# A change to a kernel

A Trainium2 kernel in raw Bass. Each change is traced through the code before it is run; then its result is given, and at the end why.

## The inputs

From the reference program:

~~~python
D_MODEL = 1024
BATCH = 1
SEQ = 256
DEPTH = 2
N_MIXERS = 2
N_A = (DEPTH + 1) // 2
N_B = DEPTH // 2
EPS = 1e-6
A_HEADS = 4
A_DQK = D_MODEL // 8
A_DV = D_MODEL // 4
A_CHUNK = 64
A_TOK = 2 * A_HEADS * A_DQK + 2 * A_HEADS * A_DV + 2 * A_HEADS
B_HEADS = 16
B_KV_HEADS = 2
B_GROUP = B_HEADS // B_KV_HEADS
B_HD = D_MODEL // 16
B_WINDOW = 128
B_BLOCK = 128
B_TOK = (B_HEADS + 2 * B_KV_HEADS) * B_HD
ROT_DIM = B_HD // 4
ROPE_THETA = 500000.0
N_MEM = 256
M_HEADS = 4
M_HD = D_MODEL // 8
M_Q = M_HEADS * M_HD
A_IN = A_TOK + M_Q
B_IN = B_TOK + M_Q
A_OUT = A_HEADS * A_DV + M_Q
B_OUT = B_HEADS * B_HD + M_Q
D_FF = 256 * ((8 * D_MODEL // 3 + 255) // 256)
DEPTH_2 = 1
CHUNK = 64
SSD_EXPAND = 2
SSD_INNER = SSD_EXPAND * D_MODEL
SSD_HEAD_DIM = 64
SSD_HEADS = SSD_INNER // SSD_HEAD_DIM
SSD_GROUPS = 4
SSD_HPG = SSD_HEADS // SSD_GROUPS
SSD_STATE = 128
SSD_CONV = 4
SSD_XBC = SSD_INNER + 2 * SSD_GROUPS * SSD_STATE
SCONV_DIM = D_MODEL
SCONV_K = 3
def setup_inputs(seed=0):
    out = dict(first_inputs(seed))
    for name, value in second_inputs(seed + 1).items():
        if name != "x":
            out[name + "_2"] = value
    return out
def setup_inputs(seed=0):
    import zlib
    import numpy as np
    out = dict(_drawn_inputs(seed))
    spreads = {}
    factors = {'mem_norm_g': 8.0,
     'ffn2_norm_g': 2.892,
     'xa_q_norm_g': 8.0,
     'xa_k_norm_g': 8.0,
     'a_h_norm_g': 3.782,
     'b_q_norm_g': 8.0,
     'b_k_norm_g': 8.0,
     'b_sinks': 200.0,
     'ssd_conv_b_2': 30.692,
     'norm_mix_w_2': 3.495,
     'd_skip_2': 57.0,
     'ssd_norm_w_2': 41.845,
     'norm_ffn_w_2': 5.353}
    for name, (base, spread) in spreads.items():
        noise = np.random.default_rng([zlib.crc32(name.encode()), seed]).standard_normal(out[name].shape)
        drawn = base * np.exp(spread * noise) if base else spread * noise
        out[name] = __import__('jax').numpy.asarray(drawn.astype(out[name].dtype))
    for name, factor in factors.items():
        out[name] = (out[name] * factor).astype(out[name].dtype)
    return out
~~~

## The kernel

This version passes the check below. Parts that the changes do not touch are left out, as marked.

~~~python
from contextlib import ExitStack
import concourse.bass as bass
import numpy as np
from concourse import mybir
F32 = mybir.dt.float32
F32R = mybir.dt.float32r
I32 = mybir.dt.int32
ALU = mybir.AluOpType
ACT = mybir.ActivationFunctionType
AXX = mybir.AxisListType.X
P = 128
T = 256
D = 1024
# ... lines 14 to 16 left out
RING = 3
UNIT = 2048
EPS = 1e-6
# ... lines 20 to 25 left out
SETS = {"lnexp": "natural_log_exp_and_others", "silu": "silu_and_others", "exp": "exp_and_others"}
# ... lines 27 to 34 left out
    def at(self, step):
        return self.known[step] if self.known else 1
def plan_units():
    first, opens = {}, []
    def add(name, pattern):
        first[name] = len(opens)
        opens.extend(c == "g" for c in pattern)
# ... lines 42 to 64 left out
def build(nc, a, out, known=None):
    U, OPENS = plan_units()
    NU = len(OPENS)
    fills = [sum(OPENS[v] for v in range(u + 1) if v % RING == u % RING) for u in range(NU)]
    counts = {e: Count((known or {}).get(e)) for e in ("vec", "act", "pe", "pool", "root")}
    vec, act_, pe_, pool_, root_ = (counts[e] for e in ("vec", "act", "pe", "pool", "root"))
    with ExitStack() as ctx:
        def sb(name, shape, dt=F32):
            return ctx.enter_context(nc.sbuf_tensor(name, shape, dt))
        def sem(name):
            return ctx.enter_context(nc.semaphore(name))
        w_raw = sb("w_raw", [P, RING, UNIT])
        w_hi = sb("w_hi", [P, RING, UNIT], F32R)
        w_lo = sb("w_lo", [P, RING, UNIT], F32R)
# ... lines 79 to 81 left out
        y_hi = sb("y_hi", [P, 16, T], F32R)
        y_lo = sb("y_lo", [P, 16, T], F32R)
        rstd = sb("rstd", [P, T])
        r2 = sb("r2", [P, T])
        norms = sb("norms", [P, 12])
        ssq, rn_v, rn_y, rn_t, rcol = norms[:, 0:4], norms[:, 4:6], norms[:, 6:8], norms[:, 8:10], norms[:, 10:12]
        ident = sb("ident", [P, P])
        ones = sb("ones", [P, P])
        cols = sb("cols", [P, 3, P])
# ... lines 91 to 103 left out
        small = sb("small", [P, 64])
# ... lines 105 to 107 left out
        ps = ctx.enter_context(nc.psum_tensor("ps", [P, 8, 512], F32))
        STAT = 7
# ... lines 110 to 113 left out
        rows = tiles(KB(44, 1.5), P)
        pos = KB(39, 1).bitcast(I32)
        sq_out = tiles(KB(0, 8), D)
        gate_s, h_s = tiles(KB(8, 2)), tiles(KB(10, 2))
        memin = tiles(KB(24, 8), D)
        fin_gain, x_gain, yout = KB(12, 4), tiles(KB(16, 8), D), tiles(KB(24, 8), D)
        w_landed = [sem(f"w_landed{s}") for s in range(RING)]
        w_rounded = sem("w_rounded")
        w_split = sem("w_split")
        w_used = sem("w_used")
# ... lines 124 to 130 stand in the diff
        fin_loaded = sem("fin_loaded")
        x_new = sem("x_new")
        xh_ready, xl_ready = sem("xh_ready"), sem("xl_ready")
        squared, stat_done = sem("squared"), sem("stat_done")
        rs_vec, rs_act = sem("rs_vec"), sem("rs_act")
        ffn_gu, ffn_silu, ffn_h, ffn_ht, ffn_hh, ffn_hl = (sem(n) for n in ("ffn_gu", "ffn_silu", "ffn_h", "ffn_ht", "ffn_hh", "ffn_hl"))
        vec_done, act_done, pe_done, pool_done = (sem(n) for n in ("vec_done", "act_done", "pe_done", "pool_done"))
        def g_src(w, c):
            v = w.rearrange("(k p) c -> p k c", p=P)[:, :, bass.ds(c, 256)]
            return v[:, 0:4], v[:, 4:8]
# ... lines 141 to 143 left out
        FFNS = [(a["ffn1_w_in"][0], a["ffn1_w_in"][0], FF, a["ffn1_w_out"][0]), (a["ffn2_w_in"][0], a["ffn2_w_in"][0], FF, a["ffn2_w_out"][0]),
                (a["ffn1_w_in"][1], a["ffn1_w_in"][1], FF, a["ffn1_w_out"][1]), (a["ffn2_w_in"][1], a["ffn2_w_in"][1], FF, a["ffn2_w_out"][1]),
                (a["w_gate_2"][0], a["w_up_2"][0], 0, a["w_down_2"][0])]
        def gu_src(f, half, i):
            gate, up, at, _ = FFNS[f]
# ... lines 149 to 153 left out
        vec_rows = []
# ... lines 155 to 172 left out
        vector("b_q", a["b_q_norm_g"], 1)
        vector("b_k", a["b_k_norm_g"], 1)
        vector(tuple(f"sconv_w{k}" for k in range(3)), m128(a["sconv_w_2"][0]), 24)
# ... lines 176 to 182 stand in the diff
        PHASES = [("mem", "mem", None), ("ffn0", "ffn0", None), ("mixa", "mix0", 0.5), ("ffn1", "ffn1", 1.0),
                  ("ffn2", "ffn2", 0.5), ("mixb", "mix1", 0.5), ("ffn3", "ffn3", 1.0), ("ssd", "ssd", 0.5),
                  ("ffn4", "ffn4", 0.5),
                  ("final", "final", 1.0)]
        MIXES = [p[0] for p in PHASES if not p[0].startswith("ffn")]
# ... lines 188 to 200 stand in the diff
            return (4 + (U[{"ssd": "dt"}.get(name, name)] + 2) % RING, STAT)[k // 2 % 2]
        def block_of(n, k):
            return ps[:, turn_bank(n, k), (k % 2) * T:(k % 2) * T + T]
        def normed_of(n):
            return (xg_hi, xg_lo) if n else (y_hi, y_lo)
        nth = {int(p[0][3:]): k for k, p in enumerate(q for q in PHASES if q[0].startswith("ffn"))}
# ... lines 207 to 274 left out
        def bank(u):
            return 4 + u % RING
        def wide(ap, n=2):
            return ap.unsqueeze(1).broadcast_to([ap.shape[0], n, ap.shape[1]])
# ... lines 279 to 288 stand in the diff
                    sp.wait_ge(w_split, u - RING + 1 + 6 * i)
                raw = w_raw[:, u % RING, :]
                for j, part in enumerate(src):
                    if split_cols:
# ... lines 293 to 299 stand in the diff
                    for half in range(2):
                        load(v + half, gu_src(f, half, i), n, split_cols=True)
                gate_up(u, 0)
                for i in (1, 2):
                    gate_up(u + 3 * i - 1, i)
                    load(u + 3 * i + 1, down_src(f, i - 1))
                if f == 4:
                    sp.dma_start(fin_gain, a["final_norm_w_2"].partition_broadcast(P)).then_inc(fin_loaded, 16)
                with sp.Fori(0, (NI - 3) // 2) as n:
                    for j in range(2):
                        i, v = 3 + j, u + 8 + 3 * j
                        gate_up(v, 2 * n + i, n)
# ... lines 312 to 318 stand in the diff
                for j in range(2):
                    sp.dma_start(gate_bias[:, j:j + 1], a["a_gate_b"][0][4 * j:4 * j + 4].unsqueeze(1)).then_inc(loaded, 16)
                for dst, src in ((dt_bias, a["dt_bias_2"]), (a_log, a["a_log_2"])):
                    sp.dma_start(dst, src[0].unsqueeze(1)).then_inc(loaded, 16)
                for dst, src in ((sinks[:, :], a["b_sinks"]), (d_all, a["d_skip_2"]), (pos, a["positions"])):
                    sp.dma_start(dst, src[0].partition_broadcast(P)).then_inc(loaded, 16)
# ... lines 325 to 331 stand in the diff
            def mixa():
                for j, c in enumerate([A_GATES] + [256 * k for k in range(12)][:4] + [D + 256 * k for k in range(4)]
                                      + [A_TOK, A_TOK + 256] + [2 * D + 256 * k for k in range(4)]):
                    load(U["mixa"] + j, g_src(a["a_w_in"][0], c))
                for j in range(6):
                    load(U["mixa_out"] + j, d_src(a["a_w_out"][0], 256 * j))
# ... lines 338 to 342 left out
            def ssd():
# ... lines 344 to 364 left out
                for j in range(4):
                    load(U["sproj"] + j, g_src(a["w_sconv_proj_2"][0], 256 * j))
                for j in range(4):
                    load(U["w_o"] + j, d_src(a["w_o_2"][0], 256 * j))
            for name, _, _ in PHASES:
                if name.startswith("ffn"):
# ... lines 371 to 384 stand in the diff
            pool.memset(rows[:, :, :], 0.0).then_inc(pool_done, pool_("rows 0"))
            pool.memset(ones[:, :], 1.0).then_inc(pool_done, pool_("ones"))
            pool.memset(ident[:, :], 0.0).then_inc(pool_done, pool_("ident 0"))
            pool.wait_ge(pool_done, pool_.at("ident 0"))
            pool.affine_select(out=ident[:, :], in_=ident[:, :], compare_op=ALU.not_equal, fill=1.0, base=0,
                               pattern=[[-1, P]], channel_multiplier=1).then_inc(pool_done, pool_("ident"))
            def fill(dst, name, steps):
                pool.memset(dst, 0.0).then_inc(pool_done, pool_(name + " 0"))
                for j, (view, value, base, pattern, compare) in enumerate(steps):
                    pool.wait_ge(pool_done, pool_.at(f"{name} {j}"))
# ... lines 395 to 431 left out
            def ssd():
                def squares(i):
                    pool.wait_ge(act_done, act_.at(f"S zsq {i}"))
                    if i < 4:
                        pool.wait_ge(pool_done, pool_.at(f"S s {(7, 15, 15, 23)[i]}"))
# ... lines 437 to 439 left out
                    pool.tensor_tensor(s_zsq[:, i % 4], z[:, 0], z[:, 1], ALU.add).then_inc(pool_done, pool_(f"S zsq {i}"))
# ... lines 441 to 443 left out
                    for i in {14: (0,), 15: (1,), 18: (2, 3), 21: (4, 5), 22: (6, 7)}.get(c, ()):
                        squares(i)
# ... lines 446 to 461 stand in the diff
                for k in range(4 * half_, 4 * half_ + 4):
                    act.wait_ge(turned, 2 * n + half_ + 1)
# ... lines 464 to 470 stand in the diff
                    act.wait_ge(x_new, 4 * (n - 2) + tt + 3)
                act.activation(sq_out[:, tt], (x if n else memin)[:, tt], ACT.Square, accum_out=ssq[:, tt:tt + 1]).then_inc(squared, 1)
            def norm(n, gain, u):
                round_(u + 1)
                high(n, gain, 0)
                round_(u + 2)
# ... lines 477 to 486 stand in the diff
                act.activation(y, y, ACT.Exp, scale=-0.5).then_inc(rs_act, 1)
            def ffn(f, n, gain):
                u = U[f"ffn{f}"]
                if f:
                    norm(n, gain, u)
# ... lines 492 to 537 left out
                    step(u + 8 + 6 * (bodies - 1), NI - 2, 1)
                    step(u + 11 + 6 * (bodies - 1), NI - 1, 0)
            def mem(n, gain):
# ... lines 541 to 559 stand in the diff
                for j in range(2):
                    evacuated(u + j)
                    q = xq[:, 2 * j:2 * j + 2]
                    act.activation(xsq[:, 2 * j:2 * j + 2], q, ACT.Square).then_inc(act_done, act_(f"{tag} xsq {j}"))
                    act.activation(q, q, ACT.Identity, scale=gain_qk[:, layer:layer + 1]).then_inc(act_done, act_(f"{tag} xq {j}"))
            def mem_exps(tag, p):
                act.wait_ge(vec_done, vec.at(f"{tag} m -max"))
                for h in range(4):
                    for tt in range(2):
                        c = 2 * h + tt
                        act.activation(p[:, c], ps[:, h, tt * T:tt * T + T], ACT.Exp, scale=m_r[:, c:c + 1], bias=m_stat[:, c:c + 1],
                                       accum_out=m_sum[:, c:c + 1]).then_inc(act_done, act_(f"{tag} m exp {c}"))
# ... lines 572 to 580 left out
            def mixa(n, gain):
# ... lines 582 to 625 left out
                def tanh(j):
                    evacuated(u + 11 + j)
                    act.activation(a_o[:, 2 * j:2 * j + 2], a_o[:, 2 * j:2 * j + 2], ACT.Tanh,
                                   scale=0.5).then_inc(act_done, act_(f"A tanh {j}"))
                def high(j):
                    act.wait_ge(vec_done, vec.at(f"A y {j}"))
                    act.activation(y_hi[:, 2 * j:2 * j + 2], a_h[:, 2 * j:2 * j + 2], ACT.Copy).then_inc(act_done, act_(f"A hi {j}"))
# ... lines 633 to 648 left out
            def mixb(n, gain):
# ... lines 650 to 681 left out
                def exps(b):
                    act.wait_ge(vec_done, vec.at(f"B sink {b}"))
                    for h in range(4 * b, 4 * b + 4):
                        for blk, (lo, hi) in enumerate(BLOCKS):
                            s = b_s[:, h % 8, lo:hi]
                            act.activation(s, s, ACT.Exp, scale=b_r[:, blk, h:h + 1], bias=b_stat[:, 1, h, blk:blk + 1],
                                           accum_out=b_stat[:, 2, h, blk:blk + 1]).then_inc(act_done, act_(f"B exp {h} {blk}"))
# ... lines 689 to 713 left out
            def ssd(n, gain):
# ... lines 715 to 729 left out
                def tap(c, at):
                    q = 2 * (c % 2)
                    evacuated(U["bc"] + at)
                    for t in range(2):
                        act.activation(s_cv[:, q + t], s_in[:, q + t], ACT.Identity, scale=col("conv_w3", conv_tile(c) + t),
                                       bias=col("conv_b", conv_tile(c) + t)).then_inc(act_done, act_(f"S tap {c} {t}"))
# ... lines 736 to 744 left out
                def exps(j):
                    use("exp")
                    for h in range(4 * j, 4 * j + 4):
                        if h % 2 == 0:
                            act.wait_ge(vec_done, vec.at(f"S seg {h}"))
                            for i in (h, h + 1):
                                act.activation(s_e[:, i % 6, P:2 * P], half(i % 4 // 2, i)[:, P:], ACT.Exp,
                                               bias=bias_col[:, 64 + i:65 + i]).then_inc(act_done, act_(f"S e {i} 1"))
# ... lines 753 to 794 left out
                for j in range(4):
# ... lines 796 to 802 left out
                    for t in range(2):
                        act.activation(tiles(sc_v[:, q])[:, t], tiles(sc_prod[:, q])[:, t], ACT.Identity,
                                       scale=col("sconv_w2", 2 * j + t)).then_inc(act_done, act_(f"S stap {j} {t}"))
                conv_high(3)
                for j in range(4):
                    round_(U["sproj"] + j + 2)
                    act.wait_ge(vec_done, vec.at(f"S merged {j}"))
                    act.activation(xg_hi[:, 2 * j:2 * j + 2], s_merged[:, 2 * j:2 * j + 2], ACT.Copy).then_inc(act_done, act_(f"S mhi {j}"))
                for j in range(3):
                    round_(U["w_o"] + j + 2)
            def branch_gate(g, name, j):
                evacuated(U[name] + j)
                act.activation(g, g, ACT.Tanh, scale=0.5).then_inc(act_done, act_(f"S {name} {j}"))
            def z_square(i):
                act.wait_ge(vec_done, vec.at(f"S yz {i}"))
                act.activation(s_z[i], s_x[:, 2 * i:2 * i + 2], ACT.Square).then_inc(act_done, act_(f"S zsq {i}"))
            def high_tiles(ks):
# ... lines 820 to 826 stand in the diff
                    ffn(int(name[3:]), n, gain)
# ... lines 828 to 842 stand in the diff
            def split(u, i=0):
                if isinstance(i, int) and u + 6 * i >= NU:
                    return
                s = u % RING
# ... lines 847 to 852 stand in the diff
                    dve.wait_ge(xh_ready, 8 * n + (k | 1) + 1)
                    dve.scalar_tensor_tensor(out=xl[:, k], in0=block_of(n, k), scalar=col(gain, k),
                                             in1=xh[:, k].bitcast(F32), op0=ALU.mult,
                                             op1=ALU.subtract).then_inc(xl_ready, 1)
            def add(n, factor, u, j):
                tt, h = quarters(n)[j]
                xc = x[:, tt, 512 * h:512 * h + 512]
                if j < 3:
                    dve.wait_ge(acc_ready, 3 * (n - 2) + j + 1)
                else:
                    dve.wait_ge(w_used, u)
                dve.scalar_tensor_tensor(out=xc, in0=quarter(tt, h), scalar=factor, in1=xc,
                                         op0=ALU.mult, op1=ALU.add).then_inc(x_new, 1)
            def norm(n, gain, factor, u):
# ... lines 867 to 873 left out
            def root(*args, **kw):
                for _ in root_steps(*args, **kw):
                    pass
            def root_steps(result, stat, v, y, t, scale, eps=EPS, name=None):
# ... lines 878 to 886 left out
                dve.wait_ge(rs_vec, 4 * k + 2)
                dve.scalar_tensor_tensor(out=t, in0=t, scalar=-0.5, in1=v, op0=ALU.mult,
                                         op1=ALU.mult).then_inc(rs_vec, 1)
                yield
                dve.wait_ge(rs_vec, 4 * k + 3)
                dve.scalar_tensor_tensor(out=result, in0=t, scalar=1.5, in1=y, op0=ALU.add,
                                         op1=ALU.mult).then_inc(rs_vec, 1)
                dve.wait_ge(rs_vec, 4 * k + 4)
            def token_root(n):
                dve.wait_ge(squared, 2 * n + 2)
# ... lines 897 to 902 stand in the diff
            def evac(dst, u, i=0, scale=1.0, r=None):
                dve.wait_ge(w_used, u + 1 + 6 * i)
                dve.scalar_tensor_tensor(out=dst, in0=tiles(ps[:, bank(u), :]), scalar=scale, in1=wide(rstd[:, :] if r is None else r),
                                         op0=ALU.mult, op1=ALU.mult).then_inc(drained[u % RING], 1)
            def ffn(f, n, gain, factor):
# ... lines 908 to 951 left out
                if peel:
                    step(u + 8 + 6 * (bodies - 1), NI - 2, 1)
# ... lines 954 to 977 stand in the diff
                r = KB(48, 4)
                dve.wait_ge(vec_done, vec.at("M ksum"))
# ... lines 980 to 990 left out
            def rope_angles():
# ... lines 992 to 997 left out
                for j, shift in ((1, 0.0), (0, 0.25)):
# ... lines 999 to 1008 left out
                    src = ang
                    for k, c in enumerate((c1, c2, c3)):
# ... lines 1011 to 1013 left out
                        src = rope[:, j]
# ... lines 1015 to 1039 left out
            def mixa(n, gain, factor):
# ... lines 1041 to 1061 left out
                one = ones[0:4, 0:1].broadcast_to([4, T])
# ... lines 1063 to 1155 left out
                        dve.tensor_tensor(b_s[:, h % 8], ps[:, BANK["S", h], 0:384], window[:, :], ALU.add).then_inc(vec_done, vec(f"B s {h}"))
# ... lines 1157 to 1426 left out
            def low_a(j):
                dve.wait_ge(act_done, act_.at(f"A hi {j}"))
                dve.tensor_tensor(y_lo[:, 2 * j:2 * j + 2], a_h[:, 2 * j:2 * j + 2], y_hi[:, 2 * j:2 * j + 2].bitcast(F32),
                                  ALU.subtract).then_inc(vec_done, vec(f"A lo {j}"))
# ... lines 1431 to 1437 left out
            dve.memset(pair_rows[:, :], 0.0).then_inc(vec_done, vec("pair_rows 0"))
            dve.wait_ge(vec_done, vec.at("pair_rows 0"))
# ... lines 1440 to 1446 stand in the diff
                    ffn(int(name[3:]), n, gain, factor)
                elif name != "final":
# ... lines 1449 to 1475 stand in the diff
            def block_passes(dst, wsl, w_at, xh, xl, start, stop, inc=None):
                s = wsl
                hi, lo = w_hi[:, s, w_at:w_at + P], w_lo[:, s, w_at:w_at + P]
                pe.matmul(dst, hi, xh, start=start, stop=False, skip_group_check=True)
# ... lines 1480 to 1502 stand in the diff
                    if ready and n == 0:
                        ready(k)
                    last = block_passes(ps[:, b, n * T:n * T + T], s, k * 256 + off, xh[:, kt0 + k],
                                        xl[:, kt0 + k], opens and n == 0 and k == 0, k == 7)
                last.then_inc(w_used, 1)
            def gate_up(u, half_, it=0, norm=None, first=None):
                s = u % RING
                pe.wait_ge(w_split, u + 1 + 6 * it)
                for tt in range(2):
                    if first is not None:
                        pe.wait_ge(ffn_h, first + tt)
                    for k in range(4):
# ... lines 1515 to 1517 left out
                        tok = slice(tt * P, tt * P + P)
# ... lines 1519 to 1521 left out
                    if norm is not None and norm > 1 and half_ == 0 and tt == 0:
                        turn(norm, 2)
                        turn(norm, 3)
                last.then_inc(w_used, 1)
            def d_unit(u, it=0, Y=None, y0=0, start=False, norm=None, hidden=None):
                s = u % RING
                yh, yl = Y or (y_hi, y_lo)
# ... lines 1529 to 1534 stand in the diff
                    if norm is not None and j < 3:
                        last.then_inc(acc_ready, 1)
                    if norm is not None and norm < len(PHASES) - 1 and j in (1, 2):
                        turn(norm, j - 1)
                    if hidden and j == 1:
                        hidden()
                last.then_inc(w_used, 1)
            def turn(n, j):
                tt, h = QUARTERS[j]
                if n > 1:
                    pe.wait_ge(x_new, 4 * (n - 2) + j + 1)
                for k in range(4 * h, 4 * h + 4):
                    last = pe.transpose(block_of(n, k)[:, tt * P:tt * P + P], (x if n else memin)[:, tt, k * P:k * P + P], ident[:, :])
                if tt:
                    last.then_inc(turned, 1)
            def token_row(n):
                pe.wait_ge(rs_vec, root_.at(f"norm {n}") + 3)
                for tt in range(2):
                    last = pe.matmul(ps[:, STAT, tt * P:tt * P + P], rcol[:, tt:tt + 1].broadcast_to([P, P]), ident[:, :], start=True, stop=True)
                last.then_inc(stat_done, 1)
            def ffn(f, n):
# ... lines 1556 to 1583 left out
                        gate_up(u + 8 + 3 * j, 0, b)
                        gate_up(u + 9 + 3 * j, 1, b)
                        down(u + 10 + 3 * j, 2 * b + 2 + j, j, b, hidden=lambda: hidden(2 * b + 3 + j))
# ... lines 1587 to 1604 stand in the diff
                    last = pe.matmul(ps[:, h // 2, (h % 2) * T:(h % 2) * T + T], ones[:, :], tiles(KB(40, 4))[:, h],
                                     start=True, stop=True)
                last.then_inc(pe_done, pe_("M ksum"))
                g_unit(u + 3, X=(y_hi, y_lo))
# ... lines 1609 to 1832 left out
            def ssd(n):
# ... lines 1834 to 1898 left out
                for j in range(4):
                    k = U["aproj"] + 2 * j
                    pe.wait_ge(vec_done, vec.at("S lo 7"))
                    g_unit(k, X=(y_hi, y_lo))
                    pe.wait_ge(vec_done, vec.at("S lo 15"))
                    g_unit(k + 1, X=(y_hi, y_lo), kt0=8, into=k, opens=False)
                for j in range(12):
                    g_unit(U["sconv"] + j)
                for j in range(4):
                    g_unit(U["sproj"] + j, X=(y_hi, y_lo), ready=lambda k: pe.wait_ge(vec_done, vec.at(f"S slo {k // 2}")))
                for j in range(4):
# ... lines 1910 to 1921 stand in the diff
                    ffn(int(name[3:]), n)
                elif name != "final":
                    {"mem": mem, "mixa": mixa, "mixb": mixb, "ssd": ssd}[name](n)
# ... lines 1925 to 1930 left out
def kernel(**inputs):
# ... lines 1932 to 1940 left out
    _, marks = program(None)
    nc, _ = program(marks)
    return run_bass_kernel_spmd(nc, [arrays], core_ids=[0]).results[0]["out_0_dram"]
~~~

## The check

Each version is built for the chip and then run in the instruction-level simulator with its race detector on. The run must end, and the outputs must be finite and agree with the reference within bounds. A version can fail by a data race, a semaphore race, a deadlock, NaN or inf, wrong values, a read of memory that it has not written, or a refusal by the build. The simulator fills memory that was never written with NaN and refuses most reads of bytes that still belong to an earlier tile.

## Change 1, to the kernel above

~~~diff
--- before.py
+++ after.py
@@ -124,7 +124,9 @@
         drained = [sem(f"drained{b}") for b in range(RING)]
         loaded = sem("loaded")
         gain_loaded = sem("gain_loaded")
-        x_loaded, mem_loaded = sem("x_loaded"), sem("mem_loaded")
+        x_loaded, mem_loaded = sem("x_loaded"), [sem(f"mem_loaded{h}") for h in range(2)]
+        half_landed = [sem(f"half_landed{u}") for u in range(2)]
+        half_rounded, half_split = sem("half_rounded"), sem("half_split")
         stored = sem("stored")
         acc_ready = sem("acc_ready")
         turned = sem("turned")
@@ -176,7 +178,8 @@
         vector(tuple(f"conv_w{k}" for k in range(4)), m128(a["ssd_conv_w_2"][0]), 96, 1)
         vector("conv_b", r128(a["ssd_conv_b_2"][0]), 24, 1)
         vector("ssd_norm", r128(a["ssd_norm_w_2"][0]), 16, 2)
-        N_SMALL = sum(P // v[1].shape[1] for v in vec_rows[1:]) + 8
+        N_SMALL = sum(P // v[1].shape[1] for v in vec_rows[2:]) + 8
+        N_EARLY = 24
         def col(name, k=0):
             tile, at = GAIN[name]
             return cols[:, tile, at + k:at + k + 1]
@@ -188,13 +191,15 @@
         LAST = ([p[0] for p in PHASES if p[0].startswith("ffn")] or [""])[-1]
         norm_of = {p[0]: (n, p[1], p[2]) for n, p in enumerate(PHASES)}
         QUARTERS = ((0, 0), (1, 0), (0, 1), (1, 1))
+        FINAL = ((0, 0, 512), (0, 512, 512), (1, 0, 512), (1, 512, 256), (1, 768, 256))
+        fin_sum, fin_b, fin_v, fin_y, fin_t = (small[:, 8 * k:8 * k + 8] for k in range(5))
         def quarters(n):
             return QUARTERS if n < len(PHASES) - 1 else ((0, 0), (0, 1), (1, 0), (1, 1))
         def quarter(tt, half):
             return ps[:, 2 * half + tt, :]
         def turn_bank(n, k):
             name = PHASES[n][0]
-            if n == 1:
+            if n < 2:
                 return k // 2
             if name.startswith("ffn"):
                 return 6 + k // 2 % 2
@@ -279,10 +284,15 @@
         block = ctx.enter_context(nc.Block())
         @block.sync
         def _(sp):
-            sp.dma_start(memin, a["mem"][0].rearrange("(k p) d -> p k d", p=P)).then_inc(mem_loaded, 16)
+            def mem_half(h):
+                sp.dma_start(memin[:, :, 512 * h:512 * h + 512], a["mem"][0].rearrange("(k p) d -> p k d", p=P)[:, :, 512 * h:512 * h + 512]).then_inc(mem_loaded[h], 16)
+            mem_half(0)
             sp.wait_ge(pool_done, pool_.at("rows 0"))
-            sp.dma_start(rows[0:8, 0, :], vec_rows[0][1]).then_inc(gain_loaded, 16)
-            def load(u, src, i=0, split_cols=False):
+            for at, ap, n, _ in vec_rows[0:2]:
+                sp.dma_start(rows[at:at + n, 0, :], ap).then_inc(gain_loaded, 16)
+            def landing(u, j):
+                return half_landed[u] if u < 2 and j == 0 else w_landed[u % RING]
+            def load(u, src, i=0, split_cols=False, between=None):
                 if isinstance(i, int) and u + 6 * i >= NU:
                     return
                 if u >= RING:
@@ -293,7 +303,9 @@
                         dst = raw.rearrange("p (k c) -> p k c", k=4)[:, :, 256 * j:256 * j + 256]
                     else:
                         dst = raw[:, 1024 * j:1024 * j + 1024].rearrange("p (k c) -> p k c", k=part.shape[1])
-                    sp.dma_start(dst, part).then_inc(w_landed[u % RING], 16)
+                    sp.dma_start(dst, part).then_inc(landing(u, j), 16)
+                    if j == 0 and between:
+                        between()
             def ffn(f):
                 u = U[f"ffn{f}"]
                 def gate_up(v, i, n=0):
@@ -312,7 +324,7 @@
                         load(v + 2, down_src(f, 2 * n + i - 1), n)
                 load(u + 3 * NI - 1, down_src(f, NI - 1))
             def small_inputs():
-                for at, ap, n, tile in vec_rows[1:]:
+                for at, ap, n, tile in vec_rows[2:]:
                     w = ap.shape[1]
                     for c in range(0, P, w):
                         sp.dma_start(rows[at:at + n, tile, c:c + w], ap).then_inc(loaded, 16)
@@ -325,7 +337,7 @@
                 sp.dma_start(inv_freq[:, :], a["inv_freq"]).then_inc(loaded, 16)
             def mem():
                 for j in range(3):
-                    load(U["mem"] + j, g_src(a["mem_w_kv"], 256 * j))
+                    load(U["mem"] + j, g_src(a["mem_w_kv"], 256 * j), between=None if j else lambda: mem_half(1))
                 sp.dma_start(x[:, :, :], a["x"][0].rearrange("(k p) d -> p k d", p=P)).then_inc(x_loaded, 16)
                 small_inputs()
                 load(U["mem"] + 3, g_src(a["mem_w_kv"], 768))
@@ -371,14 +383,15 @@
                     ffn(int(name[3:]))
                 elif name != "final":
                     {"mem": mem, "mixa": mixa, "mixb": mixb, "ssd": ssd}[name]()
-            for tt in range(2):
-                for h in range(2):
-                    if h:
-                        sp.wait_ge(vec_done, vec.at(f"out {tt}"))
-                    else:
-                        sp.wait_ge(act_done, act_.at(f"out {tt}"))
-                    f = slice(512 * h, 512 * h + 512)
-                    sp.dma_start(out[0][tt * P:tt * P + P, f], yout[:, tt, f]).then_inc(stored, 16)
+            def store(tt, h):
+                f = slice(512 * h, 512 * h + 512)
+                sp.dma_start(out[0][tt * P:tt * P + P, f], yout[:, tt, f]).then_inc(stored, 16)
+            sp.wait_ge(vec_done, vec.at("out 0 1"))
+            store(0, 1)
+            sp.wait_ge(pool_done, pool_.at("out 0 0"))
+            store(0, 0)
+            sp.wait_ge(vec_done, vec.at("out 1 1"))
+            store(1, 1)
             sp.wait_ge(stored, 64)
         @block.gpsimd
         def _(pool):
@@ -446,16 +459,28 @@
             for name, _, _ in PHASES[:-1]:
                 if name in ("mixa", "mixb", "ssd"):
                     {"mixa": mixa, "mixb": mixb, "ssd": ssd}[name]()
+            n = norm_of["final"][0]
+            for tt in range(2):
+                pool.wait_ge(vec_done, vec.at("F gain"))
+                pool.wait_ge(x_new, 4 * (n - 2) + 2 * tt + 1)
+                pool.tensor_tensor(x_gain[:, tt, 0:512], x[:, tt, 0:512], fin_gain[:, 0:512], ALU.mult).then_inc(pool_done, pool_(f"x gain {tt}"))
+            pool.wait_ge(vec_done, vec.at("F r 0"))
+            pool.wait_ge(pool_done, pool_.at("x gain 0"))
+            pool.tensor_tensor(yout[:, 0, 0:512], x_gain[:, 0, 0:512], rcol[:, 0:1].broadcast_to([P, 512]), ALU.mult).then_inc(pool_done, pool_("out 0 0"))
         @block.scalar
         def _(act):
             roots = [0]
             def round_(u, i=0):
                 if isinstance(i, int) and u + 6 * i >= NU:
                     return
-                act.wait_ge(w_landed[u % RING], 32 * (u // RING + 1) + 64 * i)
+                act.wait_ge(w_landed[u % RING], 32 * (u // RING + 1) - (16 if u % RING < 2 else 0) + 64 * i)
                 if u >= RING:
                     act.wait_ge(w_used, u - RING + 1 + 6 * i)
                 act.activation(w_hi[:, u % RING, :], w_raw[:, u % RING, :], ACT.Copy).then_inc(w_rounded, 1)
+            def round_half(u, j):
+                act.wait_ge(w_landed[u] if j else half_landed[u], 16)
+                c = slice(1024 * j, 1024 * j + 1024)
+                act.activation(w_hi[:, u, c], w_raw[:, u, c], ACT.Copy).then_inc(w_rounded if j else half_rounded, 1)
             def evacuated(u, i=0):
                 act.wait_ge(drained[u % RING], fills[u] + 2 * i)
             def high(n, gain, half_):
@@ -464,7 +489,8 @@
                     act.activation(normed_of(n)[0][:, k], block_of(n, k), ACT.Identity, scale=col(gain, k)).then_inc(xh_ready, 1)
             def square(n, tt):
                 if n == 0:
-                    act.wait_ge(mem_loaded, 16)
+                    for h in range(2):
+                        act.wait_ge(mem_loaded[h], 16)
                 elif n == 1:
                     act.wait_ge(x_loaded, 16)
                 else:
@@ -477,10 +503,11 @@
                 square(n, 0)
                 high(n, gain, 1)
                 square(n, 1)
-            def root(y, v):
+            def root(y, v, load=True):
                 k = roots[0]
                 roots[0] += 1
-                act.preload_act_table_set(SETS["lnexp"])
+                if load:
+                    act.preload_act_table_set(SETS["lnexp"])
                 act.wait_ge(rs_vec, 4 * k + 1)
                 act.activation(y, v, ACT.Ln).then_inc(rs_act, 1)
                 act.wait_ge(rs_act, 2 * k + 1)
@@ -541,19 +568,21 @@
                 u = U["mem"]
                 act.wait_ge(vec_done, vec.at("mem gain"))
                 high(n, gain, 0)
-                round_(u + 1)
+                round_half(u, 1)
                 high(n, gain, 1)
+                for j in range(2):
+                    round_half(u + 1, j)
                 for tt in range(2):
                     square(n, tt)
+                root(rn_y, rn_v, load=False)
                 round_(u + 2)
-                root(rn_y, rn_v)
-                round_(u + 3)
-                for half_ in range(2):
-                    high(n + 1, PHASES[1][1], half_)
                 for j in range(2):
                     evacuated(u + j)
                     act.activation(tiles(KB(40 + 2 * j, 2)), mem_k[:, 2 * j:2 * j + 2],
                                    ACT.Square).then_inc(act_done, act_(f"M sq {j}"))
+                round_(u + 3)
+                for half_ in range(2):
+                    high(n + 1, PHASES[1][1], half_)
                 round_(u + 4)
                 round_(u + 5)
             def query_squares(tag, u, xq, xsq, layer):
@@ -820,7 +849,8 @@
                 for k in ks:
                     act.wait_ge(vec_done, vec.at(f"S yn {k}"))
                     act.activation(y_hi[:, k], s_x[:, k], ACT.Copy).then_inc(act_done, act_(f"S hi {k}"))
-            round_(0)
+            act.preload_act_table_set(SETS["lnexp"])
+            round_half(0, 0)
             for name, gain, _ in PHASES:
                 n = norm_of[name][0]
                 if name.startswith("ffn"):
@@ -828,15 +858,28 @@
                 elif name != "final":
                     {"mem": mem, "mixa": mixa, "mixb": mixb, "ssd": ssd}[name](n, gain)
             n = norm_of["final"][0]
-            for tt in range(2):
-                for h in range(2):
-                    j = 2 * tt + h
-                    act.wait_ge(x_new, 4 * (n - 2) + j + 1)
-                    act.activation(sq_out[:, tt, 512 * h:512 * h + 512], x[:, tt, 512 * h:512 * h + 512], ACT.Square, accum_out=ssq[:, j:j + 1]).then_inc(squared, 1)
-                root(rn_y[:, tt:tt + 1], rn_v[:, tt:tt + 1])
-                act.wait_ge(rs_vec, 4 * roots[0])
-                act.wait_ge(vec_done, vec.at(f"x gain {tt}"))
-                act.activation(yout[:, tt, 0:512], x_gain[:, tt, 0:512], ACT.Identity, scale=rcol[:, tt:tt + 1]).then_inc(act_done, act_(f"out {tt}"))
+            act.preload_act_table_set(SETS["lnexp"])
+            def sum_square(k):
+                tt, c, w = FINAL[k]
+                act.wait_ge(x_new, 4 * (n - 2) + k + 1)
+                act.activation(sq_out[:, tt, c:c + w], x[:, tt, c:c + w], ACT.Square, accum_out=fin_sum[:, k:k + 1]).then_inc(act_done, act_(f"F sq {k}"))
+            def seed(tt, k):
+                act.wait_ge(vec_done, vec.at(f"F b {tt}"))
+                act.wait_ge(act_done, act_.at(f"F sq {k}"))
+                act.activation(fin_y[:, tt:tt + 1], fin_sum[:, k:k + 1], ACT.Ln, scale=1.0 / D, bias=fin_b[:, tt:tt + 1]).then_inc(act_done, act_(f"F ln {tt}"))
+                act.wait_ge(act_done, act_.at(f"F ln {tt}"))
+                act.activation(fin_y[:, tt:tt + 1], fin_y[:, tt:tt + 1], ACT.Exp, scale=-0.5).then_inc(act_done, act_(f"F y {tt}"))
+            sum_square(0)
+            sum_square(1)
+            seed(0, 1)
+            for k in (2, 3, 4):
+                sum_square(k)
+            seed(1, 4)
+            act.wait_ge(vec_done, vec.at("F r 1"))
+            act.wait_ge(pool_done, pool_.at("x gain 1"))
+            act.activation(yout[:, 1, 0:512], x_gain[:, 1, 0:512], ACT.Identity, scale=rcol[:, 1:2]).then_inc(act_done, act_("out 1 0"))
+            act.wait_ge(act_done, act_.at("out 1 0"))
+            act.dma_start(out[0][P:, 0:512], yout[:, 1, 0:512]).then_inc(stored, 16)
         @block.vector
         def _(dve):
             roots = [0]
@@ -847,6 +890,11 @@
                 dve.wait_ge(w_rounded, u + 1 + 6 * i)
                 dve.tensor_tensor(w_lo[:, s, :], w_raw[:, s, :], w_hi[:, s, :].bitcast(F32),
                                   ALU.subtract).then_inc(w_split, 1)
+            def split_half(u, j):
+                dve.wait_ge(w_rounded if j else half_rounded, u + 1)
+                c = slice(1024 * j, 1024 * j + 1024)
+                dve.tensor_tensor(w_lo[:, u, c], w_raw[:, u, c], w_hi[:, u, c].bitcast(F32),
+                                  ALU.subtract).then_inc(w_split if j else half_split, 1)
             def low(n, gain, half_):
                 xh, xl = normed_of(n)
                 for k in range(4 * half_, 4 * half_ + 4):
@@ -897,6 +945,8 @@
                 root(rcol, ssq[:, 0:2], rn_v, rn_y, rn_t, 1.0 / D, name=f"norm {n}")
             def token_row(n):
                 token_root(n)
+                row_copy(n)
+            def row_copy(n):
                 dve.wait_ge(stat_done, MIXES.index(PHASES[n][0]) + 1)
                 dve.tensor_copy(rstd[:, :], ps[:, STAT, 0:T]).then_inc(vec_done, vec(f"rstd {n}"))
                 dve.wait_ge(vec_done, vec.at(f"rstd {n}"))
@@ -954,24 +1004,27 @@
                     step(u + 11 + 6 * (bodies - 1), NI - 1, 0)
             def mem(n, gain, factor):
                 u = U["mem"]
-                split(u)
+                split_half(u, 0)
                 low(n, gain, 0)
-                split(u + 1)
+                split_half(u, 1)
                 low(n, gain, 1)
+                for j in range(2):
+                    split_half(u + 1, j)
+                token_root(n)
                 split(u + 2)
-                dve.wait_ge(pe_done, pe_.at("vectors"))
-                dve.tensor_copy(cols[:, 0, 8:], ps[:, 3, 8:P]).then_inc(vec_done, vec("cols 0"))
-                dve.tensor_copy(cols[:, 1:, :], ps[:, 3, P:3 * P].rearrange("p (a b) -> p a b", a=2)).then_inc(vec_done, vec("cols"))
-                token_row(n)
+                row_copy(n)
                 evac(mem_k[:, 0:2], u)
                 evac(mem_k[:, 2:4], u + 1)
                 split(u + 3)
                 for half_ in range(2):
                     low(n + 1, PHASES[1][1], half_)
                 evac(tiles(KB(32, 2)), u + 2)
-                split(u + 4)
+                dve.wait_ge(pe_done, pe_.at("vectors"))
+                dve.tensor_copy(cols[:, 0, N_EARLY:], ps[:, STAT, N_EARLY:P]).then_inc(vec_done, vec("cols 0"))
+                dve.tensor_copy(cols[:, 1:, :], ps[:, STAT, P:3 * P].rearrange("p (a b) -> p a b", a=2)).then_inc(vec_done, vec("cols"))
                 dve.wait_ge(pe_done, pe_.at("M ksum"))
                 dve.tensor_copy(KB(44, 4), ps[:, 0:2, :].rearrange("p a b -> p (a b)")).then_inc(vec_done, vec("M ksum"))
+                split(u + 4)
                 evac(tiles(KB(34, 2)), u + 3)
                 split(u + 5)
             def mem_keys():
@@ -1440,7 +1493,7 @@
             for j in range(2):
                 dve.memset(pair_rows[64 * j:64 * j + 64, 16 + j:17 + j], 1.0).then_inc(vec_done, vec(f"pair_rows {j + 1}"))
             dve.wait_ge(pe_done, pe_.at("mem gain"))
-            dve.tensor_copy(cols[:, 0, 0:8], ps[:, STAT, 0:8]).then_inc(vec_done, vec("mem gain"))
+            dve.tensor_copy(cols[:, 0, 0:N_EARLY], ps[:, STAT, 0:N_EARLY]).then_inc(vec_done, vec("mem gain"))
             for name, gain, factor in PHASES:
                 n = norm_of[name][0]
                 if name.startswith("ffn"):
@@ -1449,27 +1502,52 @@
                     {"mem": mem, "mixa": mixa, "mixb": mixb, "ssd": ssd}[name](n, gain, factor)
             n, gain, factor = norm_of["final"]
             dve.wait_ge(fin_loaded, 16)
-            def final_root(tt):
-                c = slice(tt, tt + 1)
-                dve.wait_ge(squared, 2 * n + 2 * tt + 2)
-                dve.tensor_tensor(ssq[:, c], ssq[:, 2 * tt:2 * tt + 1], ssq[:, 2 * tt + 1:2 * tt + 2], ALU.add).then_inc(vec_done, vec(f"ssq {tt}"))
-                dve.wait_ge(vec_done, vec.at(f"ssq {tt}"))
-                root(rcol[:, c], ssq[:, c], rn_v[:, c], rn_y[:, c], rn_t[:, c], 1.0 / D)
-            def gained(tt):
-                dve.wait_ge(x_new, 4 * (n - 2) + 2 * tt + 1)
-                dve.tensor_tensor(x_gain[:, tt, 0:512], x[:, tt, 0:512], fin_gain[:, 0:512], ALU.mult).then_inc(vec_done, vec(f"x gain {tt}"))
+            dve.tensor_scalar(fin_gain, fin_gain, -0.5, None, ALU.mult).then_inc(vec_done, vec("F gain"))
+            def final_add(k):
+                tt, c, w = FINAL[k]
+                if k < 4:
+                    dve.wait_ge(acc_ready, 3 * (n - 2) + k + 1)
+                else:
+                    dve.wait_ge(w_used, NU)
+                xc = x[:, tt, c:c + w]
+                dve.scalar_tensor_tensor(out=xc, in0=quarter(tt, c // 512)[:, c % 512:c % 512 + w], scalar=factor, in1=xc,
+                                         op0=ALU.mult, op1=ALU.add).then_inc(x_new, 1)
+            def one(ap, tt):
+                return ap[:, tt:tt + 1]
+            def refine(tt):
+                dve.wait_ge(act_done, act_.at(f"F y {tt}"))
+                dve.wait_ge(vec_done, vec.at(f"F v {tt}"))
+                dve.tensor_scalar(one(fin_t, tt), one(fin_y, tt), one(fin_y, tt), one(fin_v, tt), ALU.mult, ALU.mult).then_inc(vec_done, vec(f"F t {tt}"))
+                dve.wait_ge(vec_done, vec.at(f"F t {tt}"))
+                dve.scalar_tensor_tensor(out=one(rcol, tt), in0=one(fin_t, tt), scalar=-3.0, in1=one(fin_y, tt), op0=ALU.add,
+                                         op1=ALU.mult).then_inc(vec_done, vec(f"F r {tt}"))
+                dve.wait_ge(vec_done, vec.at(f"F r {tt}"))
+            def last_sum(tt, k):
+                dve.wait_ge(act_done, act_.at(f"F sq {k}"))
+                dve.wait_ge(vec_done, vec.at(f"F b {tt}"))
+                dve.scalar_tensor_tensor(out=one(fin_v, tt), in0=one(fin_sum, k), scalar=1.0 / D, in1=one(fin_b, tt), op0=ALU.mult,
+                                         op1=ALU.add).then_inc(vec_done, vec(f"F v {tt}"))
             def output(tt):
                 dve.scalar_tensor_tensor(out=yout[:, tt, 512:], in0=x[:, tt, 512:], scalar=rcol[:, tt:tt + 1], in1=fin_gain[:, 512:],
-                                         op0=ALU.mult, op1=ALU.mult).then_inc(vec_done, vec(f"out {tt}"))
-            add(n, factor, NU, 0)
-            add(n, factor, NU, 1)
-            gained(0)
-            final_root(0)
-            add(n, factor, NU, 2)
-            add(n, factor, NU, 3)
-            gained(1)
+                                         op0=ALU.mult, op1=ALU.mult).then_inc(vec_done, vec(f"out {tt} 1"))
+            final_add(0)
+            final_add(1)
+            dve.wait_ge(act_done, act_.at("F sq 0"))
+            dve.tensor_scalar(one(fin_b, 0), one(fin_sum, 0), 1.0 / D, EPS, ALU.mult, ALU.add).then_inc(vec_done, vec("F b 0"))
+            last_sum(0, 1)
+            final_add(2)
+            refine(0)
+            final_add(3)
+            final_add(4)
+            dve.wait_ge(act_done, act_.at("F sq 2"))
+            dve.tensor_scalar(one(fin_t, 2), one(fin_sum, 2), 1.0 / D, EPS, ALU.mult, ALU.add).then_inc(vec_done, vec("F part"))
+            dve.wait_ge(act_done, act_.at("F sq 3"))
+            dve.wait_ge(vec_done, vec.at("F part"))
+            dve.scalar_tensor_tensor(out=one(fin_b, 1), in0=one(fin_sum, 3), scalar=1.0 / D, in1=one(fin_t, 2), op0=ALU.mult,
+                                     op1=ALU.add).then_inc(vec_done, vec("F b 1"))
             output(0)
-            final_root(1)
+            last_sum(1, 4)
+            refine(1)
             output(1)
         @block.tensor
         def _(pe):
@@ -1480,23 +1558,28 @@
                 pe.matmul(dst, hi, xl, start=False, stop=False, skip_group_check=True)
                 last = pe.matmul(dst, lo, xh, start=False, stop=stop, skip_group_check=True)
                 return last
-            def row_passes(dst, xh, xl, s, at, start, stop):
-                hi, lo = w_hi[:, s, at:at + 512], w_lo[:, s, at:at + 512]
+            def row_passes(dst, xh, xl, s, at, start, stop, width=512):
+                hi, lo = w_hi[:, s, at:at + width], w_lo[:, s, at:at + width]
                 pe.matmul(dst, xh, hi, start=start, stop=False, skip_group_check=True)
                 pe.matmul(dst, xh, lo, start=False, stop=False, skip_group_check=True)
                 return pe.matmul(dst, xl, hi, start=False, stop=stop, skip_group_check=True)
-            def g_unit(u, i=0, X=None, kt0=0, offs=(0, P), into=None, norm=None, opens=True, ready=None):
+            def g_unit(u, i=0, X=None, kt0=0, offs=(0, P), into=None, norm=None, opens=True, ready=None, halves=False):
                 s, b = u % RING, 4 + (u if into is None else into) % RING
                 xh, xl = X or (xg_hi, xg_lo)
-                pe.wait_ge(w_split, u + 1 + 6 * i)
+                if halves:
+                    pe.wait_ge(half_split, u + 1)
+                else:
+                    pe.wait_ge(w_split, u + 1 + 6 * i)
                 if opens and fills[u] > 1:
                     pe.wait_ge(drained[s], fills[u] - 1 + 2 * i)
                 order = [(n, off, k) for n, off in enumerate(offs) for k in range(8)]
-                if norm is not None:
+                if norm is not None or halves:
                     order = [(n, off, k) for h in range(2) for n, off in enumerate(offs) for k in range(4 * h, 4 * h + 4)]
                 for n, off, k in order:
+                    if halves and (n, k) == (0, 4):
+                        pe.wait_ge(w_split, u + 1)
                     if norm is not None and n == 0:
-                        if k == 4:
+                        if norm and k == 4:
                             turn(norm, 2)
                             turn(norm, 3)
                         pe.wait_ge(xl_ready, 8 * norm + k + 1)
@@ -1529,6 +1612,14 @@
                 pe.wait_ge(w_split, u + 1 + 6 * it)
                 for j, (tt, h) in enumerate(quarters(norm or 0)):
                     tok = slice(tt * P, tt * P + P)
+                    if j == 3 and norm == len(PHASES) - 1:
+                        for c in (0, 256):
+                            for k in range(2):
+                                last = row_passes(quarter(tt, h)[:, c:c + 256], yh[:, y0 + k, tok], yl[:, y0 + k, tok], s, k * D + 512 * h + c,
+                                                  start and k == 0, k == 1, width=256)
+                            if c == 0:
+                                last.then_inc(acc_ready, 1)
+                        continue
                     for k in range(2):
                         last = row_passes(quarter(tt, h), yh[:, y0 + k, tok], yl[:, y0 + k, tok], s, k * D + 512 * h,
                                           start and k == 0, k == 1)
@@ -1587,18 +1678,18 @@
                 down(u + 3 * NI - 1, NI - 1, 0, norm=n + 1)
             def mem(n):
                 u = U["mem"]
-                g_unit(u, X=(y_hi, y_lo), norm=n)
-                pe.wait_ge(loaded, 16 * N_SMALL)
-                for tile in range(3):
-                    last = pe.transpose(ps[:, 3, tile * P:tile * P + P], rows[:, tile, :], ident[:, :])
-                last.then_inc(pe_done, pe_("vectors"))
-                g_unit(u + 1, X=(y_hi, y_lo))
+                g_unit(u, X=(y_hi, y_lo), norm=n, halves=True)
+                g_unit(u + 1, X=(y_hi, y_lo), halves=True)
                 token_row(n)
                 pe.wait_ge(x_loaded, 16)
-                pe.wait_ge(vec_done, vec.at("cols"))
                 for j in range(4):
                     turn(n + 1, j)
                 g_unit(u + 2, X=(y_hi, y_lo))
+                pe.wait_ge(loaded, 16 * N_SMALL)
+                pe.wait_ge(vec_done, vec.at(f"rstd {n}"))
+                for tile in range(3):
+                    last = pe.transpose(ps[:, STAT, tile * P:tile * P + P], rows[:, tile, :], ident[:, :])
+                last.then_inc(pe_done, pe_("vectors"))
                 pe.wait_ge(xl_ready, 8 * n + 16)
                 for h in range(4):
                     pe.wait_ge(act_done, act_.at(f"M sq {h // 2}"))
@@ -1910,12 +2001,13 @@
                     pe.wait_ge(vec_done, vec.at(f"S mlo {j}"))
                     d_unit(U["w_o"] + j, Y=(xg_hi, xg_lo), y0=2 * j, start=j == 0, norm=n + 1 if j == 3 else None)
             pe.wait_ge(pool_done, pool_.at("ident"))
-            pe.wait_ge(gain_loaded, 16)
-            pe.transpose(ps[:, STAT, 0:8], rows[0:8, 0, :], ident[0:8, 0:8]).then_inc(pe_done, pe_("mem gain"))
-            pe.wait_ge(mem_loaded, 16)
-            pe.wait_ge(vec_done, vec.at("mem gain"))
-            for j in range(2):
-                turn(0, j)
+            for h in range(2):
+                pe.wait_ge(mem_loaded[h], 16)
+                turn(0, 2 * h)
+                turn(0, 2 * h + 1)
+                if h == 0:
+                    pe.wait_ge(gain_loaded, 32)
+                    pe.transpose(ps[:, STAT, 0:N_EARLY], rows[0:N_EARLY, 0, :], ident[0:N_EARLY, 0:N_EARLY]).then_inc(pe_done, pe_("mem gain"))
             for name, _, _ in PHASES:
                 n = norm_of[name][0]
                 if name.startswith("ffn"):
~~~

### Trace

1. The diff, hunk by hunk.
- Semaphores: `mem_loaded` becomes a pair; `half_landed[2]`, `half_rounded` and `half_split` are new.
- `N_SMALL` now counts `vec_rows[2:]`; `N_EARLY = 24`.
- `FINAL` has five pieces; `fin_*` are five 8-column views of `small`; `turn_bank` gives `k // 2` for n = 0.
- Sync: `memin` is loaded in two column halves, two gain vectors come early, and units 0 and 1 land in halves.
- Stores: three from sync, one from scalar.
- Pool: `x gain 0`, `x gain 1`, `out 0 0`.
- Scalar: `round_half`, reordered `mem`, and a new ending with Ln and Exp seeds.
- Vector: `split_half`, reordered `mem`, and a new ending with five adds.
- Tensor: `g_unit(halves=True)`, vector transposes moved to STAT (bank 7), and the last quarter of the last `d_unit` split into two widths of 256.

2. Do the landing counts agree? Unit 0 gives 16 to `half_landed[0]` and 16 to `w_landed[0]`. Unit 3 adds 32, so the total is 48. `round_` waits for 32*2 - 16 = 48. Slot 1 is the same at unit 4. Slot 2 at unit 2 waits for 32 and receives 32. The load of unit 3 waits for `w_split` 1, which follows `round_half(0,1)`, so the shared semaphore does not mix two units.

3. Are both halves finished before slot 0 is reused? Vector issues `split_half(0,0)` and then `split_half(0,1)`. The Trainium skill gives this engine a strict FIFO, and each split waits for its own rounding. `w_split` 1 comes from the second, so the raw bytes are free.

4. Does `g_unit(0)` read in time? The order is k 0..3 for both column blocks, then k 4..7. It waits for `half_split` 1 first and for `w_split` 1 at `(n, k) == (0, 4)`. Tile k sits at column 256*k, so k 0..3 is exactly the first 1024 columns. `start` is set only at n = 0, k = 0. Block n = 1 lands on cleared bits in the same bank and overwrites. Unit 1 repeats this with counts of 2.

5. Is there a cycle in `mem`? Scalar runs `round_half(0,0)`, high 0, `round_half(0,1)`, high 1, both halves of unit 1, the squares, the root, then unit 2. Vector runs the matching splits and lows, `token_root`, `split(2)`, then `row_copy`. The tensor engine does units 0 and 1 before `token_row`. `row_copy` needs `stat_done`, which needs only `rs_vec` from the earlier `token_root`. `evac` of unit 0 then feeds `evacuated(0)` on scalar, which stands before `round_(u + 3)`. No instruction waits on a later one.

6. Banks in `mem`. `turn(0, ...)` fills banks 0..3. `turn(1, ...)` overwrites them after `g_unit(0)` has waited for `xl_ready` 8, the last reader. The transposes of `rows` into bank 7 follow `vec.at("rstd 0")`, after vector has read STAT. The ksum matmuls in banks 0 and 1 wait for `xl_ready` 16. These close.

7. Are gains present before use? The first 24 columns must hold `mem` and `ffn0`; the lines that fill `vec_rows` are left out, so the row counts cannot be checked. Later gains follow the cols copy: the next transposes wait for `x_new`, which vector raises afterwards. `N_SMALL` adds 8 for 2 + 2 + 3 + 1 DMAs, which matches `small_inputs`.

8. The final arithmetic. `fin_gain` is multiplied by -0.5. `refine` gives t = y*y*v and r = (t - 3)*y. The product -0.5*(t - 3)*y equals y*(1.5 - 0.5*t). For token tile 1, `F part` holds sum 2 plus EPS, `F b 1` adds sum 3, and `last_sum` adds sum 4. Values agree.

9. The final waits. n = 9, so the `x_new` base is 28. Pool waits for 29 and 31, met by pieces 0 and 2, which write the columns it reads. `acc_ready` has base 21; it gets three increments, then one after the c = 0 half, so `final_add(3)` waits for 25. `final_add(4)` waits for `w_used` NU. Stores add 3*16 + 16 = 64. Scalar waits for its own `out 1 0` before its DMA. `seed(0, 1)` needs `F b 0`, which needs only `F sq 0`. No deadlock shows.

10. May vector read piece 3 when `acc_ready` reaches 25? `quarter(1, 1)` is `ps[:, 3, :]`, bank 3. The tensor engine executes
`last = row_passes(quarter(tt, h)[:, c:c + 256], ...)`
for c = 0, raises `acc_ready`, and goes straight to c = 256 with six more matmuls into columns 256..511 of bank 3. Vector meanwhile has
`dve.wait_ge(acc_ready, 3 * (n - 2) + k + 1)`
and reads `quarter(1, 1)[:, 0:256]`, all 128 partitions of bank 3. Nothing orders this read against the six matmuls; the next wait, `w_used` NU, comes only before `final_add(4)`.

11. Do disjoint columns save it? The Trainium skill's PSUM page says that a TensorE write and a VectorE read of one bank and quadrant at once raise `PSUM_COLLISION`, even at disjoint columns, and asks for guards by bank. All four quadrants are shared here. The other quarters sit in separate banks, so their early increments are safe. Elsewhere the kernel guards by bank: `low` waits for `8 * n + (k | 1) + 1`, until scalar has read both tiles of a bank.

12. Can timing separate them? Vector passes `refine(0)` first, which waits for `F y 0`, a chain begun by piece 1. By then the tensor engine has quarter 2 and half of quarter 3 to do, which is of similar length. The read then probably starts while the c = 256 matmuls run. If vector were very late, the overlap could vanish, but no semaphore forces that.

13. Remaining places. `fin_*` take 40 of the 64 columns of `small`; its other views are left out. Pool touches SBUF only. The Ln and Exp set is preloaded at the start and again before the ending.

14. Weighing: landing counts, halves, final sums and stores close. The one unclosed access is `final_add(3)` reading bank 3 while the c = 256 matmuls write it. The forecast is a PSUM bank conflict; the doubt is whether the detector judges this pair by bank or by bytes.

Verdict before the run: it fails with a data race (chance of passing: 40 in 100).

### Result

The version failed with a data race.

~~~text
PsumBankConflict: PSUM bank conflict (core 0): DVE READ(ps) and the earlier PE WRITE(ps) both use PSUM bank 3, partitions 0-31, and nothing orders them: the earlier instruction is PE instruction #8982 and engine DVE is only synchronized with PE instructions through #8976.
Prior Instruction I-12704 :  PE Matmult out=[dt.float32@ps_set+1792:[[4096, 128], [1, 256]]] in=[dt.float32r@w_hi_set+3840:[[6144, 128], [1, 256]], dt.float32r@y_lo_set+384:[[4096, 128], [1, 128]]] start_tensor_calc=False stop_tensor_calc=True tile_size=(128, 128) tile_position=(0, 0)  update:S[w_used]++1
Current Instruction I-5055 : DVE TensorScalarPtr wait:S[acc_ready]>=25 out=[dt.float32@x_set+1536:[[2048, 128], [1, 256]]] in=[dt.float32@ps_set+1536:[[4096, 128], [1, 256]], 1, dt.float32@x_set+1536:[[2048, 128], [1, 256]]] op0=AluOpType.mult reverse0=False op1=AluOpType.add reverse1=False apply_transpose=False is_tensor_scalar_addr=False is_scalar_tensor_tensor=True is_tensor_tensor_scan=False negate_second_output=False  update:S[x_new]++1
~~~

## Trying a fix

Step 10 found it. DVE's read waits only for `acc_ready` 25, from the c = 0 half; the prior write, PE instruction #8982, ends the c = 256 half in bank 3 and raises `w_used`. DVE is synchronized only through #8976, six matmuls earlier. Piece 3 needs the wait for `w_used` NU.

~~~diff
--- before.py
+++ after.py
@@ -1506,5 +1506,5 @@
             def final_add(k):
                 tt, c, w = FINAL[k]
-                if k < 4:
+                if k < 3:
                     dve.wait_ge(acc_ready, 3 * (n - 2) + k + 1)
                 else:
~~~

Pieces 3 and 4 now wait for `w_used` NU, raised by the last matmul into bank 3, while pieces 0 to 2 keep their own banks. PE waits for no final add, so no cycle arises. The increment of `acc_ready` to 25 is left without a waiter and follows the counted 24. The five sums and `x_new` counts stay. A hidden fault in the new ending, likely in left-out views of `small`, is the remaining doubt. Chance of passing: 85 in 100.

The patched version passed the check.

The patched version was not run on a chip. The patch cures the fault: both pieces of bank 3 are now read after the last matmul into it. It gives up the overlap of the add of piece 3 with the c = 256 half. The two widths and the fourth `acc_ready` increment remain in the tensor code without use. The printed lines show no second place to mend.

## Why change 1 failed

The deciding rule is on the PSUM page of the Trainium skill: a TensorE write and a VectorE read must be ordered by bank and quadrant, not by columns. Before the change, `add` for quarter 3 waited for `w_used`, and quarters 0 to 2 lay in banks of their own.

A chip would be exposed too: the page measures this pair as `PSUM_COLLISION`, with wrong reads when the two overlap in time. The failing version was not run on a chip.

The trace in hindsight. Steps 10 and 11 decided it. Recounted: 3*7 + 3 + 1 = 25; `quarter(1, 1)` is 2*1 + 1 = bank 3; landing counts 16 + 32 = 48; stores 3*16 + 16 = 64. Step 12 is a guess about timing; the missing order alone decides. Steps 7 and 13 rest on left-out lines for the first 24 gain columns and the other views of `small`; the patched version leaves both alone and passed. The result also settles the doubt in step 14: the detector judges by bank and partitions, not by bytes.

To carry over. When a matmul output is split so that its first part can be read early, check whether the later part goes to the same PSUM bank and quadrants. An increment between the parts does not order the reader against the remaining writes.
